# A change to a kernel

A Trainium2 kernel in Tile. Each change is traced through the code before it is run; then its result is given, and at the end why.

## The inputs

From the reference program:

~~~python
D_MODEL = 1024
BATCH = 1
SEQ = 1024
DEPTH = 1
D_MIX = D_MODEL
HEAD_DIM = 64
D_ATTN = D_MIX // 2
N_Q_HEADS = D_ATTN // HEAD_DIM
N_KV_HEADS = 2
Q_PER_KV = N_Q_HEADS // N_KV_HEADS
WINDOW = 128
BLOCK = WINDOW
D_SSM = D_MIX - D_ATTN
SSM_GROUP = 16
N_SSM_GROUPS = D_SSM // SSM_GROUP
STATE = 64
D_KV = N_KV_HEADS * HEAD_DIM
D_IN = D_ATTN + 2 * D_KV + D_SSM
D_FF = ((8 * D_MODEL // 3 + 127) // 128) * 128
N_MOD = 9
EPS = 1e-6
kernel_name = "hybrid_swa_sinks_s5_macaron_sandwich_adaln"
~~~

The reference program's inputs, by name, type and shape:

~~~text
x: float32 [1, 1024, 1024]
c: float32 [1, 1024]
w_ada: float32 [1, 1024, 9216]
b_ada: float32 [1, 9216]
g_pre_ff1: float32 [1, 1024]
g_post_ff1: float32 [1, 1024]
w1_gate: float32 [1, 1024, 2816]
w1_up: float32 [1, 1024, 2816]
w1_down: float32 [1, 2816, 1024]
g_pre_mix: float32 [1, 1024]
g_post_mix: float32 [1, 1024]
w_in: float32 [1, 1024, 1280]
attn_sinks: float32 [1, 8]
ssm_a_re: float32 [1, 32, 64]
ssm_a_im: float32 [1, 32, 64]
ssm_log_step: float32 [1, 32]
ssm_b_re: float32 [1, 32, 64, 16]
ssm_b_im: float32 [1, 32, 64, 16]
ssm_c_re: float32 [1, 32, 16, 64]
ssm_c_im: float32 [1, 32, 16, 64]
ssm_d: float32 [1, 512]
ssm_w_glu: float32 [1, 512, 512]
ssm_b_glu: float32 [1, 512]
g_attn_out: float32 [1, 512]
g_ssm_out: float32 [1, 512]
w_out: float32 [1, 1024, 1024]
g_pre_ff2: float32 [1, 1024]
g_post_ff2: float32 [1, 1024]
w2_gate: float32 [1, 1024, 2816]
w2_up: float32 [1, 1024, 2816]
w2_down: float32 [1, 2816, 1024]
~~~

## The kernel

This version passes the check below. Parts that the changes do not touch are left out, as marked.

~~~python
from contextlib import ExitStack
import numpy as np
import concourse.bass as bass
import concourse.tile as tile
from concourse import mybir
from concourse.masks import make_identity
from concourse._compat import with_exitstack
F32 = mybir.dt.float32
F32R = mybir.dt.float32r
I32 = mybir.dt.int32
AF = mybir.ActivationFunctionType
ALU = mybir.AluOpType
MUL, ADD, SUB, MAX, MIN = ALU.mult, ALU.add, ALU.subtract, ALU.max, ALU.min
P = 128
D = 1024
NK = 8
NT = 8
# ... lines 18 to 20 left out
NH = 8
BIG = 12582912.0
NEG = -1.0e30
@with_exitstack
def tile_layer(ctx: ExitStack, tc: tile.TileContext, a: dict, out: bass.AP, stage: str = "all"):
    nc = tc.nc
    pe, act, dve, pool, sp = nc.tensor, nc.scalar, nc.vector, nc.gpsimd, nc.sync
    cp = ctx.enter_context(tc.tile_pool(name="consts", bufs=1))
    sb = ctx.enter_context(tc.tile_pool(name="slots", bufs=1))
    sm = ctx.enter_context(tc.tile_pool(name="small", bufs=4))
    ps = ctx.enter_context(tc.tile_pool(name="banks", bufs=1, space=bass.MemoryType.PSUM))
    dr = ctx.enter_context(tc.tile_pool(name="dram", bufs=1, space=bass.MemoryType.DRAM))
    uid = [0]
    def slot(tag, shape, dt=F32):
        uid[0] += 1
        return sb.tile([P] + list(shape), dt, tag=tag, name=f"{tag}_{uid[0]}")
    def bank(tag, shape=(512,)):
        uid[0] += 1
        return ps.tile([P] + list(shape), F32, tag=tag, name=f"{tag}_{uid[0]}")
# ... lines 40 to 42 left out
    class Rot:
        def __init__(self, *tags):
            self.tags, self.i = tags, 0
        def __call__(self):
            t = self.tags[self.i % len(self.tags)]
            self.i += 1
            return t
    def names(c, *idx):
        return tuple(f"{c}{i}" for i in idx)
    def split(hi, lo, src):
        act.copy(hi, src)
        dve.tensor_tensor(lo, src, hi.bitcast(F32), op=SUB)
    def mm3(psum, wh, wl, xh, xl, first, last):
        pe.matmul(psum, wh, xh, start=first, stop=False)
        pe.matmul(psum, wh, xl, start=False, stop=False)
        pe.matmul(psum, wl, xh, start=False, stop=last)
    tr_rot = Rot("b6", "b7")
    o_rot = Rot(*names("h", *range(8)))
    ident = cp.tile([P, P], F32, name="ident")
# ... lines 62 to 65 left out
    modc = cp.tile([P, 72], F32, name="modc")
# ... lines 67 to 69 left out
    rstd_a, rstd_s, ss_a = (cp.tile([P, 8], F32, name=x) for x in ("rstd_a", "rstd_s", "ss_a"))
    sink = cp.tile([P, NH], F32, name="sink")
    crow = slot("c0", [D])
# ... lines 73 to 75 left out
    b_ada = cols[:, 0:72]
    gains = cols[:, 72:120].rearrange("p (v k) -> p v k", v=6)
    g_attn, g_ssm, b_glu, d_col = (cols[:, 120 + 4 * i : 124 + 4 * i] for i in range(4))
    x_d = [a["x"], dr.tile([NT, P, D], F32, name="x1_d"), dr.tile([NT, P, D], F32, name="x2_d"), out]
    row_d = dr.tile([3, D], F32, name="row_d")
    e_d = dr.tile([4, P, 4, 2, P], F32, name="e_d")
    f_d = dr.tile([4, P, 2, 4, P], F32, name="f_d")
    tw_d = dr.tile([4, P, 2, 512], F32, name="tw_d")
    kp_d = dr.tile([512, 240], F32, name="kp_d")
    g_ds = [dr.tile([NF, P, D], F32, name=f"g_d{i}") for i in range(2)]
    def rstd_of(ss, n, count):
        v, s, y = small(n, "rsv"), small(n, "rss"), small(n, "rsy")
        dve.tensor_scalar(v, ss, 1.0 / count, EPS, op0=MUL, op1=ADD)
        act.activation(s, v, AF.Sqrt)
        dve.reciprocal(y, s)
        dve.scalar_tensor_tensor(s, y, -0.5, y, op0=MUL, op1=MUL)
        dve.tensor_tensor(s, s, v, op=MUL)
        dve.scalar_tensor_tensor(y, s, 1.5, y, op0=ADD, op1=MUL)
        return y
    def row_rstd(src, junk):
        ss = small(1, "ss")
        act.activation(junk, src, AF.Square, accum_out=ss)
        return rstd_of(ss, 1, D)
    def ada_block(j, tag):
# ... lines 100 to 105 stand in the diff
        g = ggc[:, n, :]
        if half:
            dve.scalar_tensor_tensor(g, mod(v), 0.5, gains[:, 2 * n + 1, :], op0=MUL, op1=MUL)
        else:
            dve.tensor_tensor(g, mod(v), gains[:, 2 * n + 1, :], op=MUL)
        pool.dma_start(row_d[n].rearrange("(k p) -> p k", p=P), g)
    def scale_cols(n, v, ks=slice(0, 8)):
        dve.scalar_tensor_tensor(gsc[:, n, ks], mod(v)[:, ks], 1.0, gains[:, 2 * n, ks], op0=ADD, op1=MUL)
# ... lines 114 to 117 left out
    def to_hf(t, xs, hf):
        for b in range(2):
            pt = bank(tr_rot(), [4, P])
            for kk in range(4):
                k = 4 * b + kk
                pe.transpose(pt[:, kk, :], xs[:, k * P : (k + 1) * P], ident)
            for kk in range(4):
                act.copy(hf[4 * b + kk][:, t * P : (t + 1) * P], pt[:, kk, :])
    def to_mix(t, xs, hm):
        for b in range(2):
            pt = bank(tr_rot(), [4, P])
            for kk in range(4):
                k = 4 * b + kk
                pe.transpose(pt[:, kk, :], xs[:, k * P : (k + 1) * P], ident)
            tmp = slot(o_rot(), [4, P])
            for kk in range(4):
                k = 4 * b + kk
                dve.tensor_scalar(
                    tmp[:, kk, :], pt[:, kk, :], gsc[:, 1, k : k + 1], mod(3)[:, k : k + 1], op0=MUL, op1=ADD
# ... lines 137 to 153 stand in the diff
        def __init__(self, w):
            self.w = w
            self.seq = [(u, m) for m in self.FIRST for u in (0, 1)]
            self.seq += [(u, m) for u in range(2, NF) for m in self.ORDER]
            self.raw, self.state, self.ops, self.n = {}, {}, {}, 0
            self.r_rot = Rot(*names("r", 0, 1, 2, 3))
            self.w_rot = Rot(*names("w", 2, 3, 0, 1))
            self.t_rot = Rot("t0", "t1")
        def load(self, u):
            if u >= NF or u in self.raw:
                return
            r = [slot(self.r_rot(), [2, 512]) for _ in range(2)]
            for i in range(2):
                sp.dma_start(r[i], self.w[u // 2, u % 2, i])
            self.raw[u], self.state[u] = r, {}
        def conv(self, upto):
            while self.n < min(upto, len(self.seq)):
                u, m = self.seq[self.n]
                self.load(u)
# ... lines 173 to 187 stand in the diff
                self.ops[u, m] = op
                self.n += 1
                if m == "4":
                    self.load(u + 2)
    A_OF = {"1": "a11", "2": "a12", "3": "s4", "4": "a22", "5": "s1", "6": "s2", "7": "s3"}
    def gate_up(n, wt, A, groups, hook):
        g_d = g_ds[n // 2]
        pb_rot = Rot(*names("b", 0, 1, 2, 3, 4, 5))
        U = {}
        def step(u, m):
            op, x = wt.ops.pop((u, m)), A[A_OF[m]]
            st = U.setdefault(u, {})
            pb = bank(pb_rot())
# ... lines 201 to 213 left out
            def new(key):
                st[key] = slot(o_rot(), [512])
                return st[key]
            if m == "1":
                act.copy(new("m1"), pb)
            elif m == "6":
                dve.tensor_tensor(new("u"), st["m1"], pb, op=ADD)
            elif m == "2":
                c11 = st["m1"] if "u" in st else new("c11")
                dve.tensor_tensor(c11, st["m1"], pb, op=ADD)
                done("00", c11)
            elif m == "5":
                act.copy(new("m5"), pb)
            elif m == "7":
                pool.tensor_tensor(new("u4"), st["m5"], st["u"], op=ADD)
                dve.tensor_tensor(st["u"], st["u"], pb, op=ADD)
                pool.tensor_tensor(st["m5"], st["m5"], st["u"], op=ADD)
                done("11", st["m5"])
            elif m == "3":
                dve.tensor_tensor(st["u4"], st["u4"], pb, op=ADD)
                done("01", st["u4"])
            elif m == "4":
                dve.tensor_tensor(st["u"], st["u"], pb, op=ADD)
                done("10", st["u"])
        for i, (u, m) in enumerate(wt.seq):
            if i % 2 == 0 and i // 2 < 7:
                for g in range(len(groups) - max(0, 5 - i // 2)):
                    groups.pop(0)()
# ... lines 242 to 244 left out
    def operands(n, hf, slots, modulated):
        A = {}
# ... lines 247 to 262 left out
        def s1():
# ... lines 264 to 269 left out
        def s2():
# ... lines 271 to 273 left out
        def s3():
# ... lines 275 to 282 left out
    PASSES = [[0, 1, 2], [3, 4, 5], [6, 7]]
    W_SETS = [("w0", "w1"), ("w2", "w3"), ("a24", "a25"), ("a26", "a27")]
    def down(n, wd, then, hook, last):
# ... lines 286 to 289 left out
        x_rot = Rot("q0", "q1")
        state = {"load": 0, "conv": 0}
        def load(upto):
            while state["load"] < min(upto, len(seq)):
                s = state["load"]
                p, i = seq[s]
                w, g = slot(r_rot(), [D]), slot(gr_rot(), [P * len(PASSES[p])])
                sp.dma_start(w, wd[i])
                t0 = PASSES[p][0] * P
                sp.dma_start(g, g_d[i][:, t0 : t0 + P * len(PASSES[p])])
                raw[s] = (w, g)
                state["load"] += 1
# ... lines 302 to 313 left out
        grow = None
        todo = []
        for p, tiles in enumerate(PASSES):
            pb = {}
            for i in range(NF):
                s = p * NF + i
                conv(s + 3)
                wh, wl, gg = ops.pop(s)
                for e, t in enumerate(tiles):
                    for dh in range(2):
                        if i == 0:
                            pb[t, dh] = bank(f"b{2 * e + dh}")
# ... lines 326 to 332 stand in the diff
            for e, t in enumerate(tiles):
# ... lines 334 to 340 stand in the diff
    mb = Rot(*names("b", *range(8)))
    class Stream:
        def __init__(self, items, r_rot, ahead):
            self.items, self.r_rot, self.ahead = items, r_rot, ahead
            self.raw, self.ready, self.i = {}, {}, 0
        def load(self, upto):
            while self.i < min(upto, len(self.items)):
                ap, shape = self.items[self.i][:2]
                r = slot(self.r_rot(), shape)
                sp.dma_start(r, ap)
                self.raw[self.i] = r
                self.i += 1
        def conv(self, i):
            if i >= len(self.items) or i in self.ready:
                return
            self.load(i + 1)
            ap, shape, th, tl, *gain = self.items[i]
            hi, lo = slot(th, shape, F32R), slot(tl, shape, F32R)
            r = self.raw.pop(i)
            if gain:
                act.activation(hi, r, AF.Identity, scale=gain[0])
                dve.scalar_tensor_tensor(lo, r, gain[0], hi.bitcast(F32), op0=MUL, op1=SUB)
            else:
                split(hi, lo, r)
            self.ready[i] = (hi, lo)
            self.load(i + 1 + self.ahead)
        def get(self, i):
            self.conv(i)
            return self.ready.pop(i)
# ... lines 370 to 380 stand in the diff
        kT, vT = slot("a16", [D]), slot("a17", [D])
        qT = [slot(f"a{18 + m}", [D]) for m in range(4)]
        for i, dst in enumerate([kT, vT] + qT):
            wh, wl = st.get(i)
            st.conv(i + 1)
            for hf in range(2):
                pb = bank(mb(), [8, 64])
# ... lines 388 to 394 left out
            if i == 1:
                v_hi, v_lo = slot("a22", [NT, P], F32R), slot("a23", [NT, P], F32R)
                for b in range(2):
                    pt = bank(mb(), [4, P])
                    for k in range(4):
                        t = 4 * b + k
                        pe.transpose(pt[:, k, :], vT[:, t * P : (t + 1) * P], ident)
                    split(v_hi[:, 4 * b : 4 * b + 4, :], v_lo[:, 4 * b : 4 * b + 4, :], pt)
        bias = [slot(t, [4, 256]) for t in ("a24", "a25")]
        for i in range(2):
            sp.dma_start(bias[i], a["k_bias"][:, 4 * i : 4 * i + 4, :])
        ag = [slot(f"r{m}", [D]) for m in range(4)]
# ... lines 407 to 413 stand in the diff
            for mp in range(2):
                pb = [bank(mb(), [2, 256]) for _ in range(2)]
                for m in (2 * mp, 2 * mp + 1):
                    for kv in range(2):
                        rows = slice(64 * kv, 64 * kv + 64)
                        pe.matmul(
                            pb[kv][:, m % 2, ks],
# ... lines 421 to 425 left out
                for kv in range(2):
                    for m in (2 * mp, 2 * mp + 1):
                        hd = 4 * kv + m
                        dve.tensor_tensor_reduce(
                            pr[hd][:, ks], pb[kv][:, m % 2, ks], bias[kv][:, m, ks], 1.0, sink[:, hd : hd + 1],
                            ADD, MAX, mx[:, hd : hd + 1],
                        )
            nm, sm_, es = small(8, "nm"), small(8, "sum"), small(8, "es")
            dve.tensor_scalar(nm, mx, -1.0, None, op0=MUL)
            dve.tensor_tensor(es, sink, mx, op=SUB)
            act.activation(es, es, AF.Exp)
            for hd in range(NH):
# ... lines 438 to 447 stand in the diff
            pr = A.pop(t)
            tk = slice(t * P, (t + 1) * P)
            sq = slot("t0", [4, P])
            for kv in range(2):
                rows = slice(64 * kv, 64 * kv + 64)
                po = bank(mb(), [4, P])
                for b in range(2 - nk, 2):
                    pt = bank(mb(), [4, P])
                    for m in range(4):
                        pe.transpose(pt[:, m, :], pr[4 * kv + m][:, b * P : (b + 1) * P], ident)
                    ph, pl = slot(o_rot(), [512], F32R), slot(o_rot(), [512], F32R)
                    split(ph, pl, pt.rearrange("p m q -> p (m q)"))
                    vb = t - 1 + b
                    mm3(po.rearrange("p m q -> p (m q)"), v_hi[:, vb, :], v_lo[:, vb, :], ph, pl, b == 2 - nk, b == 1)
                act.activation(sq[rows], po[rows], AF.Square)
                for m in range(4):
                    act.copy(ag[m][rows, tk], po[rows, m, :])
            s1 = slot("t1", [P])
            dve.tensor_reduce(s1, sq.rearrange("p m q -> p q m"), op=ADD, axis=mybir.AxisListType.X)
# ... lines 467 to 472 stand in the diff
            pb = bank(mb())
            for k in range(NK):
                hh, hl = (hk(k, lo)[:, j * P : (j + 1) * P] for lo in range(2))
                wh, wl = (w[:, k % 2, :] for w in wu[k // 2])
                pe.matmul(pb, hh, wh, start=k == 0, stop=False)
                pe.matmul(pb, hh, wl, start=False, stop=False)
# ... lines 479 to 488 stand in the diff
            for b in range(2):
                pt = bank(mb(), [4, P])
                for g in range(4):
                    pe.transpose(pt[:, g, :], un[q][:, 4 * b + g].rearrange("p j h -> p (j h)"), ident)
                act.copy(u[:, 4 * b : 4 * b + 4, :], pt)
            ug.append(u)
        if stage == "u":
            for q in range(4):
# ... lines 497 to 516 stand in the diff
            for g in range(4):
                for gp in range(2):
                    rows = slice(64 * gp, 64 * gp + 64)
                    for ri in range(2):
# ... lines 521 to 527 stand in the diff
            dve.tensor_tensor(w1, ir, cs, op=MUL)
            dve.tensor_tensor(w2, ii, sn, op=MUL)
            dve.tensor_tensor(w1, w1, w2, op=ADD)
            dve.tensor_tensor(w3, ii, cs, op=MUL)
            dve.tensor_tensor(w4, ir, sn, op=MUL)
# ... lines 533 to 544 stand in the diff
                pool.memset(dst[:, :, 0], 0.0)
            b["h"] = (hr, hi)
        def ss_out(q):
            b = B.pop(q)
            yn = slot("a7", [8, P])
            py = [bank(mb(), [4, P]) for _ in range(2)]
            for g in range(4):
                for gp in range(2):
                    gr = 2 * g + gp
                    pe.matmul(py[gp][:, g, :], ug[q][:, gr, :], b["t"][:, gr, :], start=True, stop=False)
                for ri in range(2):
                    for gp in range(2):
                        rows = slice(64 * gp, 64 * gp + 64)
                        pe.matmul(py[gp][:, g, :], b["h"][ri][rows, g, :], b["f"][rows, ri, g, :], start=False, stop=ri == 1)
            for gp in range(2):
                dst = yn.rearrange("p i (g b h) -> p b g i h", g=4, b=2)[:, gp]
                act.activation(dst, py[gp].rearrange("p g (i h) -> p g i h", i=8), AF.Copy if stage == "ypre" else AF.Gelu_apprx_tanh)
            for ih in range(2):
                pt = bank(mb(), [4, P])
                for i in range(4):
                    pe.transpose(pt[:, i, :], yn[:, 4 * ih + i, :], ident)
                dst = y_t[q].rearrange("p (t i l) -> p t i l", t=8, i=8)[:, :, 4 * ih : 4 * ih + 4, :]
                act.copy(dst, pt.rearrange("p i (t l) -> p t i l", t=8))
        y_hl = {}
# ... lines 569 to 612 stand in the diff
                pb = bank(mb())
# ... lines 614 to 640 stand in the diff
            pe.matmul(pc[:, t : t + 1], sqs[:, t * P : (t + 1) * P], ones[:, 0:1], start=True, stop=True)
        dve.tensor_copy(rstd_s, rstd_of(pc, 8, 512))
        grow = load_row(1, "a12")
# ... lines 644 to 659 stand in the diff
        V = {}
        def T(name, shape=(16,)):
            if name not in V:
                V[name] = spr.tile([P] + list(shape), F32, name=name)
            return V[name]
        def exp_(dst, x):
# ... lines 666 to 681 left out
        def step_base():
# ... lines 683 to 734 left out
            for w in (1, 2, 4):
                br = pr[:, :, w : w + 1].broadcast_to([P, 16, w])
                bi = pi[:, :, w : w + 1].broadcast_to([P, 16, w])
# ... lines 738 to 745 left out
            rv = V["rv"]
# ... lines 747 to 764 left out
            bc = V["bc"].rearrange("p v (g h) -> p v g h", g=16)
            bb = V["bb"]
            tm = slot("q3", [16, 16])
# ... lines 768 to 771 left out
            dve.tensor_tensor(bb[:, 0], bb[:, 0], tm, op=SUB)
            dve.tensor_tensor(bb[:, 1], krb, bc[:, 1], op=MUL)
            dve.tensor_tensor(tm, kib, bc[:, 0], op=MUL)
            dve.tensor_tensor(bb[:, 1], bb[:, 1], tm, op=ADD)
        def cmul(dr_, di_, ar, ai, br, bi, tm, neg):
            pool.tensor_tensor(dr_, ar, br, op=MUL)
            pool.tensor_tensor(tm, ai, bi, op=MUL)
# ... lines 779 to 837 stand in the diff
            ang, n, t = (slot(x, [4, P]) for x in ("q3", "q4", "q5"))
            cv = V["cv"].unsqueeze(1).broadcast_to(sh)
            dve.tensor_tensor(ang, V["fh"][:, gs].unsqueeze(2).broadcast_to(sh), cv, op=MUL)
            dve.tensor_tensor(t, V["fl"][:, gs].unsqueeze(2).broadcast_to(sh), cv, op=MUL)
            for i in range(2):
                dve.tensor_scalar(n, ang, BIG, None, op0=ADD)
                dve.tensor_scalar(n, n, BIG, None, op0=SUB)
                dve.tensor_tensor(ang, ang, n, op=SUB)
# ... lines 846 to 857 stand in the diff
    ada_rot = Rot(*names("a", *range(8, 16)))
    def x_in(t):
        xi = slot(f"a{t}", [D])
        sp.dma_start(xi, x_d[0][t])
        r = row_rstd(xi, slot(f"a{16 + t % 2}", [D]))
        act.activation(xi, xi, AF.Identity, scale=r[:, 0:1])
        to_hf(t, xi, hf)
# ... lines 865 to 875 left out
    for k in range(NK):
        ada_in(k)
        if k == 3:
            w1.load(0)
            w1.load(1)
            w1.conv(2)
            groups.pop(0)()
# ... lines 883 to 902 stand in the diff
    def to_mix_(t, x):
        if not box:
            for lo in range(2):
                hm[lo].extend(slot(f"a{8 * lo + k}", [D], F32R) for k in range(NK))
            box.append(1)
# ... lines 908 to 916 left out
    down(0, a["w1_d"], to_mix_, hook2, before_mix)
    if stage == "ffn1":
        return dump(1)
    w2 = Weights(a["w2_gu"])
    hf = mix(hm, ins, late, w2)
    if stage in ("u", "ypre"):
        return
# ... lines 924 to 932 stand in the diff
def _cols(v, n):
    return np.asarray(v, dtype=np.float32).reshape(n, P).T
def layout(i):
    g = {k: np.asarray(v) for k, v in i.items()}
    c = np.ascontiguousarray
    o = {}
    o["x"] = c(g["x"][0].reshape(NT, 16, 8, D).transpose(0, 2, 1, 3).reshape(NT, P, D))
# ... lines 940 to 955 left out
    wo = g["w_out"][0]
# ... lines 957 to 971 left out
    bias = np.where((dist >= 0) & (dist < P), -slope[:, None, None] * dist, NEG)
# ... lines 973 to 976 left out
_OUT = (NT, P, D)
def kernel(**inputs):
    import concourse.bacc as bacc
    from concourse.bass_utils import run_bass_kernel_spmd
    nc = bacc.Bacc("TRN2", target_bir_lowering=False, num_devices=1)
    arrays, aps = {}, {}
    for name, v in layout(inputs).items():
        arrays[f"in_{name}"] = v
        aps[name] = nc.dram_tensor(f"in_{name}", v.shape, mybir.dt.from_np(v.dtype), kind="ExternalInput").ap()
    out = nc.dram_tensor("out_x", _OUT, F32, kind="ExternalOutput").ap()
    with tile.TileContext(nc) as tc:
        tile_layer(tc, aps, out)
    r = run_bass_kernel_spmd(nc, [arrays], core_ids=[0])
    return unlayout(r.results[0]["out_x"])
~~~

## The check

Each version is built for the chip and then run in the instruction-level simulator with its race detector on. The run must end, and the outputs must be finite and agree with the reference within bounds. A version can fail by a data race, a semaphore race, a deadlock, NaN or inf, wrong values, a read of memory that it has not written, or a refusal by the build. The simulator fills memory that was never written with NaN and refuses most reads of bytes that still belong to an earlier tile. Tile gives a tile its slot at its first write; tiles of one tag take their slots in the order in which the code first writes them, while other ready work may be reordered; a deadlock over slots is found when the kernel is built.

## Change 1, to the kernel above

~~~diff
--- before.py
+++ after.py
@@ -100,6 +100,11 @@
         w = slot(tag, [D])
         sp.dma_start(w, a["w_ada"][j])
         dve.tensor_tensor_reduce(w, w, crow, 1.0, b_ada[:, j : j + 1], MUL, ADD, modc[:, j : j + 1])
+    def ada_late(j, tag):
+        w = slot(tag, [D])
+        sp.dma_start(w, a["w_ada"][j])
+        pool.tensor_tensor(w, w, crow, op=MUL)
+        act.activation(w, w, AF.Identity, accum_out=modc[:, j : j + 1])
     def mod(v):
         return modc[:, 8 * v : 8 * v + 8]
     def gate_row(n, v, half):
@@ -137,17 +142,16 @@
                 )
                 hi, lo = (x[k].rearrange("p (j c) -> p j c", j=8)[:, :, 16 * t : 16 * t + 16] for x in hm)
                 split(hi, lo, tmp[:, kk, :].rearrange("p (j l) -> p j l", j=8))
-    def epilogue(n, t, f, grow, tags, then, adder=dve):
+    def epilogue(n, t, f, grow, tags, normed, adder=dve):
         xt, junk = slot(tags[0](), [D]), slot(tags[1], [D])
         sp.dma_start(xt, x_d[n][t])
         r = row_rstd(f, junk)
         dve.scalar_tensor_tensor(f, f, r[:, 0:1], grow, op0=MUL, op1=MUL)
         adder.tensor_tensor(xt, xt, f, op=ADD)
         pool.dma_start(x_d[n + 1][t], xt)
-        if then is not None:
+        if normed:
             r = row_rstd(xt, f)
             act.activation(f, xt, AF.Identity, scale=r[:, 0:1])
-            then(t, f)
     class Weights:
         ORDER = ("1", "6", "2", "5", "7", "3", "4")
         FIRST = ("1", "2", "5", "6", "7", "3", "4")
@@ -173,15 +177,15 @@
                 (r0, r1), st = self.raw[u], self.state[u]
                 b11, b12, b21, b22 = r0[:, 0], r0[:, 1], r1[:, 0], r1[:, 1]
                 if m in "56" and "t1" not in st:
-                    pool.tensor_tensor(b11, b12, b11, op=SUB)
+                    dve.tensor_tensor(b11, b12, b11, op=SUB)
                     st["t1"] = b11
                 if m == "6":
                     st["t2"] = slot(self.t_rot(), [512])
-                    pool.tensor_tensor(st["t2"], b22, b11, op=SUB)
+                    dve.tensor_tensor(st["t2"], b22, b11, op=SUB)
                 if m == "7":
-                    pool.tensor_tensor(b12, b22, b12, op=SUB)
+                    dve.tensor_tensor(b12, b22, b12, op=SUB)
                 if m == "4":
-                    pool.tensor_tensor(st["t2"], b21, st["t2"], op=SUB)
+                    dve.tensor_tensor(st["t2"], b21, st["t2"], op=SUB)
                 src = {"1": b11, "6": st.get("t2"), "2": b21, "5": b11, "7": b12, "3": b22, "4": st.get("t2")}[m]
                 op = slot(self.w_rot(), [2, 512], F32R)
                 split(op[:, 0], op[:, 1], src)
@@ -326,7 +330,7 @@
                         dk, tk = slice(512 * dh, 512 * dh + 512), slice(P * e, P * e + P)
                         mm3(pb[t, dh], gg[:, 0, tk], gg[:, 1, tk], wh[:, dk], wl[:, dk], i == 0, i == NF - 1)
                 hook(p, i)
-                if todo and i % 5 == 3:
+                if todo and i % 3 == 2:
                     todo.pop(0)()
             if grow is None:
                 grow = load_row(n, "q2")
@@ -334,7 +338,9 @@
                 f = slot(f"q{4 + e}", [D])
                 act.copy(f[:, 0:512], pb[t, 0])
                 dve.tensor_copy(f[:, 512:D], pb[t, 1])
-                todo.append(lambda t=t, f=f: epilogue(n, t, f, grow, (x_rot, "q3"), then))
+                todo.append(lambda t=t, f=f: epilogue(n, t, f, grow, (x_rot, "q3"), then is not None))
+                if then is not None:
+                    todo.append(lambda t=t, f=f: then(t, f))
         last()
         for f in todo:
             f()
@@ -370,11 +376,12 @@
     def mix_streams():
         ins = [(a["w_qkv"][i], [NK, P], *W_SETS[(i + 2) % 4]) for i in range(6)]
         ins += [(a["w_u"][i], [2, 512], f"q{2 * i}", f"q{2 * i + 1}") for i in range(4)]
-        outs = [("a24", "a25"), ("a26", "a27"), ("a0", "a1"), ("w0", "w1")]
+        outs = [("a24", "a25"), ("a26", "a27"), ("w0", "w1"), ("w2", "w3")]
+        outs2 = outs[:2] + [("a0", "a1"), ("a2", "a3")]
         late = [(a["w_out"][i], [D], *outs[i], g_attn[:, i : i + 1]) for i in range(4)]
-        late += [(a["w_glu"][i], [4, P], f"h{2 * (i % 2)}", f"h{2 * (i % 2) + 1}") for i in range(4)]
-        late += [(a["w_out"][4 + i], [D], *outs[i], g_ssm[:, i : i + 1]) for i in range(4)]
-        return Stream(ins, Rot(*names("r", 2, 3, 0, 1)), 3), Stream(late, Rot("w2", "w3"), 2)
+        late += [(a["w_glu"][i], [4, P], f"h{4 + 2 * (i % 2)}", f"h{5 + 2 * (i % 2)}") for i in range(4)]
+        late += [(a["w_out"][4 + i], [D], *outs2[i], g_ssm[:, i : i + 1]) for i in range(4)]
+        return Stream(ins, Rot(*names("r", 2, 3, 0, 1)), 3), Stream(late, Rot("a9", "r0"), 1)
     def mix(hm, st, late, next_w):
         def hk(k, lo):
             return hm[lo][k]
@@ -407,7 +414,7 @@
         A = {}
         def at_scores(t):
             nk = 1 if t == 0 else 2
-            p2 = [slot(f"a{26 + i}", [2, 2, 256]) for i in range(2)]
+            p2 = [slot(x, [2, 2, 256]) for x in (("a26", "a27"), ("a17", "c0"))[t % 2]]
             pr = {4 * kv + m: p2[m // 2][:, kv, m % 2] for kv in range(2) for m in range(4)}
             mx = small(8, "mx")
             ks = slice((2 - nk) * P, 256)
@@ -438,10 +445,8 @@
                 act.activation(pr[hd][:, ks], pr[hd][:, ks], AF.Exp, bias=nm[:, hd : hd + 1], accum_out=sm_[:, hd : hd + 1])
             dve.tensor_tensor(sm_, sm_, es, op=ADD)
             dve.reciprocal(sm_, sm_)
-            for m2 in range(2):
-                for kv in range(2):
-                    rb = sm_[:, 4 * kv + 2 * m2 : 4 * kv + 2 * m2 + 2].unsqueeze(2).broadcast_to([P, 2, nk * P])
-                    pool.tensor_tensor(p2[m2][:, kv, :, ks], p2[m2][:, kv, :, ks], rb, op=MUL)
+            for hd in range(NH):
+                dve.tensor_scalar(pr[hd][:, ks], pr[hd][:, ks], sm_[:, hd : hd + 1], None, op0=MUL)
             A[t] = pr
         def at_values(t):
             nk = 1 if t == 0 else 2
@@ -467,6 +472,18 @@
             pc = bank(mb(), [2])
             pe.matmul(pc[:, 0:1], s1, ones[:, 0:1], start=True, stop=True)
             dve.tensor_copy(ss_a[:, t : t + 1], pc[:, 0:1])
+        def ss_load(q):
+            e = slot(f"q{q % 2}", [4, 2, P])
+            tw = slot(f"q{2 + q % 2}", [2, 512])
+            f = slot(f"q{4 + q % 2}", [2, 4, P])
+            tt = slot(f"q{6 + q % 2}", [8, P])
+            sp.dma_start(e, e_d[q])
+            sp.dma_start(tw, tw_d[q])
+            for j in range(8):
+                src = kp_d[q * P : (q + 1) * P, 112 - 16 * j : 240 - 16 * j].rearrange("(g h) w -> h g w", g=8)
+                sp.dma_start(tt[16 * j : 16 * j + 16], src)
+            sp.dma_start(f, f_d[q])
+            B[q] = dict(e=e, tw=tw, f=f, t=tt)
         wu = [st.get(6 + i) for i in range(4)]
         un = [slot(t, [8, 8, 16]) for t in names("w", 0, 1, 2, 3)]
         for j in range(8):
@@ -479,10 +496,11 @@
                 pe.matmul(pb, hl, wh, start=False, stop=k == NK - 1)
             for q in range(4):
                 act.copy(un[q][:, :, j, :], pb[:, q * P : (q + 1) * P].rearrange("p (g h) -> p g h", g=8))
-            if j % 2 == 0:
-                at_scores(j // 2)
-            else:
-                at_values(j // 2)
+            if j >= 2:
+                at_values(j - 2)
+            at_scores(j)
+        B = {}
+        ss_load(0)
         ug = []
         for q in range(4):
             u = slot(f"a{q}", [8, P])
@@ -497,20 +515,7 @@
                 sp.dma_start(out[q], ug[q].rearrange("p g c -> p (g c)"))
             return None
         y_t = [slot(f"a{10 + q}", [D]) for q in range(4)]
-        W = [slot(t, [2, 512]) for t in names("a", 4, 5, 6)]
-        B = {}
-        def ss_load(q):
-            e = slot(f"q{q % 2}", [4, 2, P])
-            tw = slot(f"q{2 + q % 2}", [2, 512])
-            f = slot(f"q{4 + q % 2}", [2, 4, P])
-            tt = slot(f"q{6 + q % 2}", [8, P])
-            sp.dma_start(e, e_d[q])
-            sp.dma_start(tw, tw_d[q])
-            for j in range(8):
-                src = kp_d[q * P : (q + 1) * P, 112 - 16 * j : 240 - 16 * j].rearrange("(g h) w -> h g w", g=8)
-                sp.dma_start(tt[16 * j : 16 * j + 16], src)
-            sp.dma_start(f, f_d[q])
-            B[q] = dict(e=e, tw=tw, f=f, t=tt)
+        W = [slot(t, [512]) for t in names("h", 0, 1, 2, 3, 4, 5)]
         def ss_state(q):
             b = B[q]
             pp = [bank(mb(), [4, P]) for _ in range(2)]
@@ -521,7 +526,7 @@
                         pe.matmul(pp[ri][rows, g, :], b["e"][:, g, ri, rows], ug[q][:, 2 * g + gp, :], start=True, stop=True)
             cs, sn = b["tw"][:, 0], b["tw"][:, 1]
             ir, ii = (p_.rearrange("p g c -> p (g c)") for p_ in pp)
-            w1, w2, w3, w4, w5 = W[0][:, 0], W[0][:, 1], W[1][:, 0], W[1][:, 1], W[2][:, 0]
+            w1, w2, w3, w4, w5, w6 = W
             dc = w5.rearrange("p (g c) -> p g c", g=4)
             pool.tensor_copy(dc, r8[:, 4 * q : 4 * q + 4].unsqueeze(2).broadcast_to([P, 4, P]))
             pool.memset(dc[:, :, 0], 0.0)
@@ -533,12 +538,12 @@
             dve.tensor_tensor(w3, w3, w4, op=SUB)
             dve.tensor_tensor_scan(w2, w5, w1, 0.0, op0=MUL, op1=ADD)
             dve.tensor_tensor_scan(w4, w5, w3, 0.0, op0=MUL, op1=ADD)
-            hh = slot(f"a{8 + q % 2}", [2, 4, P])
+            hh = slot(("a8", "c0")[q % 2], [2, 4, P])
             hr, hi = hh[:, 0], hh[:, 1]
             def v3(x):
                 return x.rearrange("p (g c) -> p g c", g=4)[:, :, 0 : P - 1]
             for dst, (p0, p1), op in ((hr, (cs, sn), SUB), (hi, (sn, cs), ADD)):
-                eng, u1, u3 = (dve, w1, w3) if dst is hr else (pool, w5, W[2][:, 1])
+                eng, u1, u3 = (dve, w1, w3) if dst is hr else (pool, w5, w6)
                 eng.tensor_tensor(u1, w2, p0, op=MUL)
                 eng.tensor_tensor(u3, w4, p1, op=MUL)
                 eng.tensor_tensor(dst[:, :, 1:P], v3(u1), v3(u3), op=op)
@@ -569,44 +574,9 @@
         def y_split(q):
             y_hl[q] = tuple(slot(t, [D], F32R) for t in names("q", *((0, 2), (4, 6), (1, 3), (5, 7))[q]))
             split(*y_hl[q], y_t[q])
-        ss_load(0)
-        ss_load(1)
-        at_scores(4)
-        ss_state(0)
-        at_values(4)
-        at_scores(5)
-        ss_state(1)
-        at_values(5)
-        at_scores(6)
-        ss_out(0)
-        ss_load(2)
-        ss_state(2)
-        at_values(6)
-        at_scores(7)
-        ss_out(1)
-        ss_load(3)
-        ss_state(3)
-        at_values(7)
-        late.load(2)
-        dve.tensor_copy(rstd_a, rstd_of(ss_a, 8, 512))
-        mix_a = [[slot(f"a{16 + 4 * i + m}", [D], F32R) for m in range(4)] for i in range(2)]
-        wo = []
-        for m in range(4):
-            split(mix_a[0][m], mix_a[1][m], ag[m])
-        wo = [late.get(i) for i in range(4)]
-        ss_out(2)
-        y_split(0)
-        y_split(1)
-        ss_out(3)
-        y_split(2)
-        y_split(3)
-        if stage == "ypre":
-            for q in range(4):
-                sp.dma_start(out[q], y_t[q])
-            return None
         acc = []
-        for t in range(NT):
-            acc.append(slot(f"a{(14, 15, 4, 5, 6, 8, 9, 7)[t]}", [D]))
+        def out_a(t):
+            acc.append(slot(("r1", "r2", "r3", "a14", "a15", "a4", "a5", "a6")[t], [D]))
             tk = slice(t * P, (t + 1) * P)
             for dh in range(2):
                 dk = slice(dh * 512, dh * 512 + 512)
@@ -614,27 +584,62 @@
                 for m in range(4):
                     mm3(pb, mix_a[0][m][:, tk], mix_a[1][m][:, tk], wo[m][0][:, dk], wo[m][1][:, dk], m == 0, m == 3)
                 dve.tensor_scalar(acc[t][:, dk], pb, rstd_a[:, t : t + 1], None, op0=MUL)
+        ss_load(1)
+        at_values(6)
+        ss_state(0)
+        at_values(7)
+        late.load(1)
+        dve.tensor_copy(rstd_a, rstd_of(ss_a, 8, 512))
+        mix_a = [[slot(f"a{16 + 4 * i + m}", [D], F32R) for m in range(4)] for i in range(2)]
+        ss_state(1)
+        for m in range(4):
+            split(mix_a[0][m], mix_a[1][m], ag[m])
+        wo = [late.get(i) for i in range(4)]
+        ss_out(0)
+        ss_load(2)
+        out_a(0)
+        ss_state(2)
+        out_a(1)
+        out_a(2)
+        ss_out(1)
+        ss_load(3)
+        out_a(3)
+        ss_state(3)
+        out_a(4)
+        out_a(5)
+        ss_out(2)
+        y_split(0)
+        y_split(1)
+        out_a(6)
+        ss_out(3)
+        out_a(7)
+        y_split(2)
+        y_split(3)
+        if stage == "ypre":
+            for q in range(4):
+                sp.dma_start(out[q], y_t[q])
+            return None
         mix_s = [[slot(f"a{16 + 2 * m + i}", [D], F32R) for i in range(2)] for m in range(4)]
-        sqs = slot("r0", [D])
+        sqs = slot("a7", [D])
+        y_rot, s_rot = Rot("t0", "t1", "h0", "h1"), Rot("h2", "h3")
         for m in range(4):
             gh, gl = late.get(4 + m)
-            y2 = slot(f"a{2 + m % 2}", [D])
             for hf in range(2):
                 tk = slice(hf * 512, hf * 512 + 512)
                 pb = bank(mb())
                 for k in range(4):
                     mm3(pb, gh[:, k, :], gl[:, k, :], y_hl[k][0][:, tk], y_hl[k][1][:, tk], k == 0, k == 3)
-                act.activation(y2[:, tk], pb, AF.Sigmoid, bias=b_glu[:, m : m + 1])
+                y2 = slot(y_rot(), [512])
+                act.activation(y2, pb, AF.Sigmoid, bias=b_glu[:, m : m + 1])
+                dve.tensor_tensor(y2, y2, y_t[m][:, tk], op=MUL)
+                split(mix_s[m][0][:, tk], mix_s[m][1][:, tk], y2)
+                if m == 0:
+                    act.activation(sqs[:, tk], y2, AF.Square)
+                else:
+                    s2 = slot(s_rot(), [512])
+                    act.activation(s2, y2, AF.Square)
+                    pool.tensor_tensor(sqs[:, tk], sqs[:, tk], s2, op=ADD)
             late.conv(5 + m)
-            dve.tensor_tensor(y2, y2, y_t[m], op=MUL)
-            hi, lo = mix_s[m]
-            split(hi, lo, y2)
-            if m == 0:
-                act.activation(sqs, y2, AF.Square)
-            else:
-                s2 = slot("r1", [D])
-                act.activation(s2, y2, AF.Square)
-                dve.tensor_tensor(sqs, sqs, s2, op=ADD)
         wo = [late.get(8 + i) for i in range(4)]
         pc = bank(mb(), [8])
         for t in range(NT):
@@ -644,16 +649,19 @@
         next_w.load(0)
         next_w.load(1)
         hf = [slot(f"q{k}", [D]) for k in range(NK)]
-        x_rot = Rot("a2", "a3")
-        for t in range(NT):
-            tk = slice(t * P, (t + 1) * P)
-            for dh in range(2):
-                dk = slice(dh * 512, dh * 512 + 512)
-                pb = bank(f"b{(2 * t + dh) % 6}")
-                for m in range(4):
-                    mm3(pb, mix_s[m][0][:, tk], mix_s[m][1][:, tk], wo[m][0][:, dk], wo[m][1][:, dk], m == 0, m == 3)
-                dve.scalar_tensor_tensor(acc[t][:, dk], pb, rstd_s[:, t : t + 1], acc[t][:, dk], op0=MUL, op1=ADD)
-            epilogue(1, t, acc[t], grow, (x_rot, "a13"), lambda t, x: to_hf(t, x, hf), pool)
+        x_rot = Rot("a10", "a11")
+        for t in range(NT + 2):
+            if t < NT:
+                tk = slice(t * P, (t + 1) * P)
+                for dh in range(2):
+                    dk = slice(dh * 512, dh * 512 + 512)
+                    pb = bank(f"b{(2 * t + dh) % 6}")
+                    for m in range(4):
+                        mm3(pb, mix_s[m][0][:, tk], mix_s[m][1][:, tk], wo[m][0][:, dk], wo[m][1][:, dk], m == 0, m == 3)
+                    dve.scalar_tensor_tensor(acc[t][:, dk], pb, rstd_s[:, t : t + 1], acc[t][:, dk], op0=MUL, op1=ADD)
+                epilogue(1, t, acc[t], grow, (x_rot, "a13"), True, pool)
+            if t >= 2:
+                to_hf(t - 2, acc[t - 2], hf)
         return hf
     def prep_steps():
         spr = ctx.enter_context(tc.tile_pool(name="ssm", bufs=1))
@@ -779,59 +787,68 @@
             pool.tensor_tensor(dr_, dr_, tm, op=SUB)
             pool.tensor_tensor(di_, ar, bi, op=MUL)
             pool.tensor_tensor(tm, ai, br, op=MUL)
+            pool.tensor_tensor(di_, di_, tm, op=ADD)
             if neg:
-                dve.scalar_tensor_tensor(di_, di_, -1.0, tm, op0=MUL, op1=SUB)
-            else:
-                pool.tensor_tensor(di_, di_, tm, op=ADD)
+                dve.tensor_scalar(di_, di_, -1.0, None, op0=MUL)
         def step_e(q):
             gs = slice(4 * q, 4 * q + 4)
-            gr, gi, tm = (slot(t, [4, 8, 16]) for t in ("q3", "q4", "q5"))
-            sh = [P, 4, 8, 16]
-            rv, bb = V["rv"], V["bb"]
-            pr, pi = (rv[:, i, gs, :].unsqueeze(3).broadcast_to(sh) for i in range(2))
-            br, bi = (bb[:, i, gs, :].unsqueeze(2).broadcast_to(sh) for i in range(2))
-            cmul(gr, gi, pr, pi, br, bi, tm, False)
-            for ri, g in enumerate((gr, gi)):
-                pt = bank(tr_rot(), [4, P])
-                for k in range(4):
-                    pe.transpose(pt[:, k, :], g[:, k].rearrange("p j h -> p (j h)"), ident)
-                et = slot(o_rot(), [4, P])
-                act.copy(et, pt)
-                pool.dma_start(e_d[q, :, :, ri, :], et)
+            G = {}
+            def compute():
+                G["g"] = gr, gi = [slot(t, [4, 8, 16]) for t in ("q3", "q4")]
+                tm = slot("q5", [4, 8, 16])
+                sh = [P, 4, 8, 16]
+                rv, bb = V["rv"], V["bb"]
+                pr, pi = (rv[:, i, gs, :].unsqueeze(3).broadcast_to(sh) for i in range(2))
+                br, bi = (bb[:, i, gs, :].unsqueeze(2).broadcast_to(sh) for i in range(2))
+                cmul(gr, gi, pr, pi, br, bi, tm, False)
+            def products():
+                et = slot("c0", [4, 2, P])
+                for ri, g in enumerate(G["g"]):
+                    pt = bank(tr_rot(), [4, P])
+                    for k in range(4):
+                        pe.transpose(pt[:, k, :], g[:, k].rearrange("p j h -> p (j h)"), ident)
+                    act.copy(et[:, :, ri, :], pt)
+                pool.dma_start(e_d[q], et)
+            return compute, products
         def step_f(q):
             gs = slice(4 * q, 4 * q + 4)
-            fr, fi, tm = (slot(t, [4, 9, 16]) for t in ("q3", "q4", "q5"))
-            sh = [P, 4, 9, 16]
-            bc = V["bc"].rearrange("p v (g h) -> p v g h", g=16)
-            pw, bb = V["pw"], V["bb"]
-            pr, pi = (pw[:, i, gs, :].unsqueeze(3).broadcast_to(sh) for i in range(2))
-            cr, ci = (bc[:, 2 + i, gs, :].unsqueeze(2).broadcast_to(sh) for i in range(2))
-            cmul(fr, fi, cr, ci, pr, pi, tm, True)
-            bd = V["bd"]
-            if q == 0:
-                pool.memset(bd, 0.0)
-            for gp in range(2):
-                dve.tensor_copy(bd[64 * gp : 64 * gp + 64, :, :, gp, :], bb[64 * gp : 64 * gp + 64, :, gs, :])
-            pk = bank(tr_rot(), [P])
-            for g in range(4):
+            G = {}
+            def compute():
+                G["f"] = fr, fi = [slot(t, [4, 9, 16]) for t in ("q6", "q7")]
+                tm = slot("q5", [4, 9, 16])
+                sh = [P, 4, 9, 16]
+                bc = V["bc"].rearrange("p v (g h) -> p v g h", g=16)
+                pw, bb = V["pw"], V["bb"]
+                pr, pi = (pw[:, i, gs, :].unsqueeze(3).broadcast_to(sh) for i in range(2))
+                cr, ci = (bc[:, 2 + i, gs, :].unsqueeze(2).broadcast_to(sh) for i in range(2))
+                cmul(fr, fi, cr, ci, pr, pi, tm, True)
+                bd = V["bd"]
+                if q == 0:
+                    pool.memset(bd, 0.0)
+                    z = slot("c0", [4, 112])
+                    pool.memset(z, 0.0)
+                    pool.dma_start(kp_d.rearrange("(p g) w -> p g w", g=4)[:, :, 0:112], z)
+                for gp in range(2):
+                    pool.tensor_copy(bd[64 * gp : 64 * gp + 64, :, :, gp, :], bb[64 * gp : 64 * gp + 64, :, gs, :])
                 for ri, f in enumerate((fr, fi)):
-                    pe.matmul(
-                        pk[32 * g : 32 * g + 32, :],
-                        bd[:, ri, g].rearrange("p a h -> p (a h)"),
-                        f[:, g, 0:8, :].rearrange("p k h -> p (k h)"),
-                        start=ri == 0,
-                        stop=ri == 1,
-                    )
-            ks = slot(o_rot(), [P])
-            act.copy(ks, pk)
-            dve.scalar_tensor_tensor(ks[:, 0:16], V["delta"], d_col[:, q : q + 1], ks[:, 0:16], op0=MUL, op1=ADD)
-            pool.dma_start(kp_d[q * P : (q + 1) * P, 112:240], ks)
-            for ri, f in enumerate((fr, fi)):
-                pool.dma_start(f_d[q, :, ri].rearrange("p g (k h) -> p g k h", k=8), f[:, :, 1:9, :])
-            if q == 0:
-                z = slot(o_rot(), [4, 112])
-                pool.memset(z, 0.0)
-                pool.dma_start(kp_d.rearrange("(p g) w -> p g w", g=4)[:, :, 0:112], z)
+                    pool.dma_start(f_d[q, :, ri].rearrange("p g (k h) -> p g k h", k=8), f[:, :, 1:9, :])
+            def products():
+                bd = V["bd"]
+                pk = bank(tr_rot(), [P])
+                for g in range(4):
+                    for ri, f in enumerate(G["f"]):
+                        pe.matmul(
+                            pk[32 * g : 32 * g + 32, :],
+                            bd[:, ri, g].rearrange("p a h -> p (a h)"),
+                            f[:, g, 0:8, :].rearrange("p k h -> p (k h)"),
+                            start=ri == 0,
+                            stop=ri == 1,
+                        )
+                ks = slot("c0", [P])
+                act.copy(ks, pk)
+                dve.scalar_tensor_tensor(ks[:, 0:16], V["delta"], d_col[:, q : q + 1], ks[:, 0:16], op0=MUL, op1=ADD)
+                pool.dma_start(kp_d[q * P : (q + 1) * P, 112:240], ks)
+            return compute, products
         def step_tw(q):
             gs = slice(4 * q, 4 * q + 4)
             sh = [P, 4, P]
@@ -846,12 +863,20 @@
                 if i == 0:
                     dve.tensor_tensor(ang, ang, t, op=ADD)
             dve.scalar_tensor_tensor(n, ang, -1.0, ang, op0=MUL, op1=MIN)
-            tc_, ts_ = slot(o_rot(), [4, P]), slot(o_rot(), [4, P])
-            act.activation(tc_, n, AF.Sin, bias=V["hpi"][:, 0:1], scale=6.283185)
-            act.activation(ts_, ang, AF.Sin, scale=6.283185)
-            pool.dma_start(tw_d[q, :, 0], tc_.rearrange("p g c -> p (g c)"))
-            pool.dma_start(tw_d[q, :, 1], ts_.rearrange("p g c -> p (g c)"))
-        return [step_base] + [(lambda f=f, q=q: f(q)) for f in (step_tw, step_e, step_f) for q in range(4)]
+            tw = slot("c0", [2, 4, P])
+            act.activation(tw[:, 0], n, AF.Sin, bias=V["hpi"][:, 0:1], scale=6.283185)
+            act.activation(tw[:, 1], ang, AF.Sin, scale=6.283185)
+            pool.dma_start(tw_d[q], tw.rearrange("p r g c -> p r (g c)"))
+        def two(f, q):
+            f(q)
+            f(q + 1)
+        steps = [step_base, lambda: two(step_tw, 0), lambda: two(step_tw, 2)]
+        parts = [f(q) for q in range(4) for f in (step_e, step_f)]
+        steps.append(parts[0][0])
+        for i in range(1, 8):
+            steps.append(lambda i=i: (parts[i - 1][1](), parts[i][0]()))
+        steps.append(parts[7][1])
+        return steps
     hf = [slot(f"q{k}", [D]) for k in range(NK)]
     w1 = Weights(a["w1_gu"])
     xs = []
@@ -883,20 +908,24 @@
     sp.dma_start(sink, a["sinks"].partition_broadcast(P))
     ada_rest = [j for v in (2, 4, 3, 5, 7, 6, 8) for j in range(8 * v, 8 * v + 8)]
     rest_rot = Rot("q0", "q1", "q2")
+    prep = []
     def hook1(i):
-        if i >= 14 and i % 2 == 0 and ada_rest:
-            ada_block(ada_rest.pop(0), rest_rot())
+        if i >= 14 and i % 3 and ada_rest:
+            ada_late(ada_rest.pop(0), rest_rot())
             if not ada_rest:
+                dve.tensor_tensor(modc[:, 16:72], modc[:, 16:72], b_ada[:, 16:72], op=ADD)
                 gate_row(0, 2, True)
                 scale_cols(1, 4)
                 gate_row(1, 5, False)
                 scale_cols(2, 7)
                 gate_row(2, 8, True)
+                prep.extend(prep_steps())
+        elif prep and i % 6 == 3:
+            prep.pop(0)()
+    def hook2(p, i):
+        if prep and i % 4 == 3:
+            prep.pop(0)()
     gate_up(0, w1, A, groups, hook1)
-    prep = prep_steps()
-    def hook2(p, i):
-        if prep and p == 0 and i >= 2:
-            prep.pop(0)()
     ins, late = mix_streams()
     hm = [[], []]
     box = []
@@ -924,9 +953,9 @@
     if stage == "mix":
         return dump(2)
     A, groups = operands(2, hf, {
-        "a11": names("a", 14, 15, 4, 5), "a12": names("a", 10, 11, 6, 8), "s1": names("a", 9, 7, 2, 3),
-        "s2": names("a", 12, 13, 16, 17), "s3": names("a", 18, 19, 20, 21), "s4": names("a", 22, 23, 0, 1),
-        "a22": names("a", 24, 25, 26, 27)}, False)
+        "a11": names("a", 7, 8, 9, 14), "a12": names("a", 15, 4, 5, 6), "s1": names("a", 16, 17, 18, 19),
+        "s2": names("a", 20, 21, 22, 23), "s3": names("a", 24, 25, 26, 27), "s4": names("a", 0, 1, 2, 3),
+        "a22": names("a", 10, 11, 12, 13)}, False)
     w2.conv(2)
     gate_up(2, w2, A, groups, lambda i: None)
     down(2, a["w2_d"], None, lambda p, i: None, lambda: None)
~~~

### Trace

1. Hunks in order.
- `ada_late`: tag tile `w`, pool multiply, act sum into `modc`.
- `epilogue`: flag `normed`; `then` moves to its caller.
- `Weights.conv`: four subtractions move from pool to dve.
- `down`: `todo` pops at `i % 3 == 2`, two entries per tile.
- `mix_streams`: new `outs`, `outs2`, glu tags h4..h7, raw tags a9/r0, ahead 1.
- `at_scores`: odd t uses a17/c0; the normalise moves from pool to dve.
- `ss_load` moves up; the j loop runs `at_values(j - 2)`, then `at_scores(j)`.
- `W`: tags h0..h5, [512] each, instead of a4..a6; `hh` on a8/c0.
- The mix tail is reordered with `out_a`; glu works in halves on t0, t1, h0..h3; the last loop is skewed by two.
- `prep_steps`: compute/products split, q3..q7 and c0; hooks and the final `operands` tags change.

2. `ada_late`. Is the bias still added? `dve.tensor_tensor(modc[:, 16:72], modc[:, 16:72], b_ada[:, 16:72], op=ADD)` runs once, when `ada_rest` empties, before `gate_row` and `scale_cols`. `ada_rest` holds v = 2..8, which is columns 16..71, 56 entries. The pool operands `w` and `crow` are in SBUF, so the Trainium skill's bar on GpSimd access to PSUM does not apply. Columns match, and every column is written before the add.

3. Hook counts. NF = 22, so `wt.seq` has 14 + 140 = 154 entries. The call of `hook` sits in left-out lines; taking one call per i, entries with i >= 14 and i % 3 nonzero consume the 56 by about i = 97. Prep then pops at i = 99, 105, ..., 153, ten of 12 steps. The other two pop in `hook2` at i = 3 and 7 of pass 0, before `grow` on q2 and `f` on q4.. are written. `crow` on c0 has its last read in the final `ada_late`, before the first `tw` on c0.

4. Prep tiles. Parts run e0, f0, e1, f1, and so on. Step i runs `parts[i - 1][1]()`, then `parts[i][0]()`. For i = 2: f0 products read `bd` and q6/q7, then e1 compute writes q3, q4, q5. For i = 3: e1 products read q3/q4, then f1 compute rewrites `bd` and q6/q7, after the f0 reads. On c0 come the tw tiles, et, z, ks, et, each finished before the next is written. `et` is [4, 2, P] against `e_d[q]` [P, 4, 2, P]; `tw` is 1024 floats in c0. These fit. The interior of `step_base` is left out, and nothing is rested on it.

5. `down`. Six `todo` entries from pass 0 meet pops at i = 2, 5, 8, 11, 14, 17 of pass 1, so q4..q6 are drained before pass 1 writes its own `f`. The entry `epilogue` precedes `then` for each t. This closes.

6. Attention tiles. At j the code does `at_values(j - 2)`, then `at_scores(j)`. For j = 2, the values of t = 0 read a26/a27 before t = 2 rewrites them; for j = 3 the same holds for a17/c0. `vT` on a17 was last read in `if i == 1`. After j = 7, t = 6 holds a26/a27 and t = 7 holds a17/c0; `at_values(6)` and `at_values(7)` follow later. `hh` for q = 0 is on a8, whose `hm` reads ended with the j loop; for q = 1 it is on c0, in `ss_state(1)`, after `at_values(7)`. That order is consistent by itself.

7. `W` on h0..h5. `W = [slot(t, [512]) for t in names("h", 0, 1, 2, 3, 4, 5)]` makes six tiles once; `w1, w2, w3, w4, w5, w6 = W` uses the same six in every `ss_state`. Who else uses those tags? `o_rot = Rot(*names("h", *range(8)))`, and `at_values` does `ph, pl = slot(o_rot(), [512], F32R), slot(o_rot(), [512], F32R)`. The pool `slots` has `bufs=1`, so each h tag has one slot.

8. Does the order of calls keep the two apart? The tail reads: `ss_load(1)`, `at_values(6)`, `ss_state(0)`, `at_values(7)`, ..., `ss_state(1)`, later `ss_state(2)` and `ss_state(3)`. `at_values(6)` comes before the first write of `W`, so it is harmless. `ss_state(0)` gives all six `W` tiles their slots: `pool.tensor_copy(dc, ...)` writes w5 (h4), the dve products write w1..w4 (h0..h3), and the `hi` branch writes w6 (h5). `at_values(7)` then has nk = 2: two kv, two b, two tiles each, eight `o_rot()` calls. Eight consecutive calls of an eight-tag rotation touch h0..h7 whatever the counter is. Six of the eight tiles therefore want the slots of `W`.

9. Can `W` be released by then? A release waits for all accessors of the tile, and `ss_state(3)` still writes and reads h0..h5. So the `split(ph, pl, ...)` of six tiles in `at_values(7)` waits for work of `ss_state(3)`.

10. Could the scheduler run `ss_state(1)` to `ss_state(3)` ahead of `at_values(7)` and so free the tags? Banks settle that. With `mb` at index k, `at_values(7)` takes po, pt, pt, po, pt, pt, pc: indices k..k+6. `ss_state(1)` takes `pp` at k+7 and k+8, and k+8 is the tag of the first po, modulo 8. That po is written by `mm3(po..., ph, pl, ...)` and read by the Square and the copies into `ag`. Tiles of one tag are first written in code order, so `pp[1]` of `ss_state(1)` cannot start until po is done, and po needs the ph/pl tiles of both b for kv = 0: four tiles, consecutive in the rotation, of which at least two are in h0..h5 because only h6 and h7 lie outside. They wait for `W`, and `W` waits for `ss_state(3)`, whose banks come later in the same rotation. The cycle is closed on every schedule.

11. Was this absent earlier? `W` sat on a4, a5, a6, which `o_rot` never names, so `at_values` could follow `ss_state(0)`. The new tags remove that separation.

12. Remaining places, briefly. `mix_a` on a16..a23 is first written after `at_values(7)`, the last reader of v_hi, v_lo and a17. The `outs` sets w0..w3 follow the `un` transposes. The glu tags h4..h7, `y_rot` and `s_rot` come after `ss_state(3)` in code. In the last loop, `to_hf(t - 2, ...)` reads `acc` after its epilogue. No earlier refusal shows: the six `W` tiles are 2 KiB each on tags already holding [512] tiles.

13. Weighing: the wait cycle over h0..h5 between `at_values(7)` and the long-lived `W` is independent of schedule, and such a slot deadlock is found when the kernel is built, before any simulated value. No race or wrong value found precedes it. The forecast is a deadlock over tile slots.

Verdict before the run: it deadlocks (chance of passing: 3 in 100).

### Result

The version deadlocked.

~~~text
DeadlockException: Deadlock detected!
Tile r0_1516_8344 (needed by I-8345, InstDMACopy from kernel.py::356) is waiting for a slot of tag 'r0' of pool 'slots' (bufs=1); all of that tag's slots are held by r0_1240_7026.
Tile h0_1488_8228 (needed by I-8230, InstTensorCopy from kernel.py::53) is waiting for a slot of tag 'h0' of pool 'slots' (bufs=1); all of that tag's slots are held by h0_1452_8085.
Tile h2_1492_8246 (needed by I-8248, InstTensorCopy from kernel.py::53) is waiting for a slot of tag 'h2' of pool 'slots' (bufs=1); all of that tag's slots are held by h2_1454_8087.
Tile h4_1495_8258 (needed by I-8260, InstTensorCopy from kernel.py::53) is waiting for a slot of tag 'h4' of pool 'slots' (bufs=1); all of that tag's slots are held by h4_1456_8089.
Tile b7_1512_8296 (needed by I-8298, InstMatmult from kernel.py::526) is waiting for a slot of tag 'b7' of pool 'banks' (bufs=1); all of that tag's slots are held by b7_1483_8210.
Tile b1_1528_8366 (needed by I-8368, InstMatmult from kernel.py::559) is waiting for a slot of tag 'b1' of pool 'banks' (bufs=1); all of that tag's slots are held by b1_1487_8223.
Tile a8_1540_8477 (needed by I-8481, InstMemset from kernel.py::550) is waiting for a slot of tag 'a8' of pool 'slots' (bufs=1); all of that tag's slots are held by a8_1481_8200.
Tile q6_1534_8408 (needed by I-8411, InstDMACopy from kernel.py::484) is waiting for a slot of tag 'q6' of pool 'slots' (bufs=1); all of that tag's slots are held by q6_1435_8017.
Tile q4_1533_8407 (needed by I-8419, InstDMACopy from kernel.py::485) is waiting for a slot of tag 'q4' of pool 'slots' (bufs=1); all of that tag's slots are held by q4_1434_8016.
Tile q1_1552_8585 (needed by I-8589, InstDMACopy from kernel.py::480) is waiting for a slot of tag 'q1' of pool 'slots' (bufs=1); all of that tag's slots are held by q1_1458_8091.
[cut]
~~~

## Trying a fix

Steps 7 to 10 found it: `h0_1488`, `h2_1492` and `h4_1495` are `ph` tiles of `at_values(7)`; `h0_1452`, `h2_1454` and `h4_1456` belong to `W`. `b7_1512` is `ss_state(1)` behind the blocked `po`, `b7_1483`. `at_values(7)` must precede the first `W` write.

~~~diff
--- before.py
+++ after.py
@@ -587,6 +587,6 @@
         ss_load(1)
         at_values(6)
+        at_values(7)
         ss_state(0)
-        at_values(7)
         late.load(1)
         dve.tensor_copy(rstd_a, rstd_of(ss_a, 8, 512))
~~~

All `ph` and `pl` tiles now come before `W`, and the glu tiles on h4 to h7 come after `ss_state(3)`, so the cycle is gone without new tiles or space. The `mb` sequence also follows the new order. The later `next_w.load` on r1 to r3 waits for `acc`, which needs no r tag in the last loop. The main risk is a race or a wrong value that the build error hid, such as in `bd`, now written wholly by pool. Chance of passing: 66 in 100.

The patched version passed the check.

The run confirms that calling `at_values(7)` before `ss_state(0)` ends the deadlock; the patched version was not run on a chip. The patch cures the fault and gives up `ss_state(0)` ahead of `at_values(7)`. "must precede the first `W` write" fits `W` on h0 to h5, where it was tried; by the printed code `W` back on a4 to a6 would also end this cycle, since `out_a(5)` first takes a4 after `ss_state(3)`. The other hunks passed together, none tested alone.

## Why change 1 failed

The rule that decides is in the code and the stated slot rule: the pool `slots` has `bufs=1`, and tiles of one tag are first written in code order. A tile that later calls still use must therefore not hold a tag that a call between them draws, where those later calls in turn wait for that call. Here `pp[1]` of `ss_state(1)` waits for the bank of the first `po` of `at_values(7)`. Before the change, `W` sat on a4, a5 and a6, which `o_rot` never names, so `at_values` could stand between two calls of `ss_state`.

On a chip. The build stops while the instructions are being ordered, so no program exists and nothing reaches a chip.

The trace in hindsight. The forecast of a deadlock was right, and steps 7 to 10 decided it. The counts 154, i = 97, ten pops and 12 steps also hold for one hook call per entry. Step 3 rested on that call, which is left out, and step 4 left `step_base` open. The first build stopped at the deadlock; the patched version passed with both in place, which agrees with these steps but tests neither alone.

To carry over. When work tiles that live across several calls are moved to other tags, list every call that draws those tags between the first and last use, and count the slots of each tag. Check whether the later calls that would release the tiles wait, through a bank, a tag or data, for the call that draws.
